# A change to a kernel

A Trainium2 kernel in Tile. Each change is traced through the code before it is run; then its result is given, and at the end why.

## The inputs

From the reference program:

~~~python
D_MODEL = 1024
BATCH = 1
SEQ = 512
DEPTH = 1
ATT_GROUPS = ((128, 1), (512, 4), (2048, 16))
ATT_HEADS_PER_GROUP = 4
ATT_HEADS = ATT_HEADS_PER_GROUP * len(ATT_GROUPS)
ATT_HEAD_DIM = 128
ATT_BLOCK = 128
ATT_W = ATT_HEADS * ATT_HEAD_DIM
ATT_OUT_W = ATT_HEADS_PER_GROUP * ATT_HEAD_DIM
RET_HEADS = 4
RET_QK_DIM = D_MODEL // RET_HEADS
RET_V_DIM = 2 * D_MODEL // RET_HEADS
RET_QK_W = RET_HEADS * RET_QK_DIM
RET_V_W = RET_HEADS * RET_V_DIM
RET_CHUNK = 128
D_FF = 4 * D_MODEL
IN_SPLITS = (ATT_W, ATT_W, ATT_W, RET_QK_W, RET_QK_W, RET_V_W, RET_V_W, D_MODEL, D_MODEL)
IN_W = sum(IN_SPLITS)
EPS = 1e-6
DEPTH_2 = 2
N_A_LAYERS = DEPTH_2 // 2
N_B_LAYERS = DEPTH_2 - N_A_LAYERS
EXPAND = 2
CONV_D = EXPAND * D_MODEL
CONV_WIDTH = 3
N_HEADS = 16
HEAD_DIM = D_MODEL // N_HEADS
N_KV_GROUPS = 4
HEADS_PER_GROUP = N_HEADS // N_KV_GROUPS
ATTN_D = N_HEADS * HEAD_DIM
KV_D = N_KV_GROUPS * HEAD_DIM
N_BRANCH = 3
N_KV_STREAMS = 6
ROT_DIM = HEAD_DIM // 4
N_LOCAL = 2
def setup_inputs(seed=0):
    out = dict(first_inputs(seed))
    for name, value in second_inputs(seed + 1).items():
        if name != "x":
            out[name + "_2"] = value
    return out
def setup_inputs(seed=0):
    import zlib
    import numpy as np
    out = dict(_drawn_inputs(seed))
    spreads = {}
    factors = {'norm1_g': 2.975,
     'q_norm_g': 8.0,
     'k_norm_g': 8.0,
     'ret_gn_g': 7.076,
     'ret_gn_b': 7.146,
     'norm2_g': 2.84,
     'a_norm_2': 21.392,
     'kv_norm_2': 64.0,
     'cmp_pos_k_2': 64.0,
     'cmp_w1_k_2': 27.696,
     'cmp_w2_k_2': 28.568,
     'cmp_pos_v_2': 124.109,
     'b_norm_2': 64.0,
     'final_norm_2': 162.093,
     'w_kv_2': 3.305,
     'cmp_w1_v_2': 8.0,
     'cmp_w2_v_2': 6.757,
     'b_w_in_2': 3.22,
     'b_w_out_2': 3.173}
    for name, (base, spread) in spreads.items():
        noise = np.random.default_rng([zlib.crc32(name.encode()), seed]).standard_normal(out[name].shape)
        drawn = base * np.exp(spread * noise) if base else spread * noise
        out[name] = jnp.asarray(drawn.astype(out[name].dtype))
    for name, factor in factors.items():
        out[name] = (out[name] * factor).astype(out[name].dtype)
    return out
~~~

## The kernel

This version passes the check below. Parts that the changes do not touch are left out, as marked.

~~~python
import math
from collections import deque
from contextlib import ExitStack
import numpy as np
import concourse.bass as bass
import concourse.tile as tile
from concourse import mybir
from concourse._compat import with_exitstack
from concourse.masks import make_identity
F32 = mybir.dt.float32
F32R = mybir.dt.float32r
BF16 = mybir.dt.bfloat16
I32 = mybir.dt.int32
AF = mybir.ActivationFunctionType
ALU = mybir.AluOpType
AX = mybir.AxisListType
PSUM = bass.MemoryType.PSUM
DRAM = bass.MemoryType.DRAM
S = 512
D = 1024
NEG = -1e30
EPS = 1e-6
RS = -1.0 / 8192
import os
RATE = (1.7, 1.7, 1.6, 2.4)
VEC = {}
for _n, _c in (
    ("norm1", 8), ("norm2", 8), ("anorm", 8), ("kvnorm", 8), ("bnorm", 8), ("qg", 12), ("kg", 12),
    ("rg", 16), ("rb", 16), ("conv", 48), ("posk", 16), ("posv", 16),
):
    VEC[_n] = (sum(v[1] for v in VEC.values()), _c)
NVEC = sum(v[1] for v in VEC.values())
class Weights:
    def __init__(self, nc, pool, ahead=1, ahead_dma=2):
        self.nc, self.pool = nc, pool
        self.plan, self.raws, self.ready = [], deque(), deque()
        self.n_dma = self.n_split = self.n_out = 0
        self.ahead, self.ahead_dma = ahead, ahead_dma
        self.todo, self.lazy, self.sub = deque(), False, nc.vector
    def _dma(self):
        w, k0, nk, cols, gain = self.plan[self.n_dma]
        n = sum(c for _, c in cols)
        kt = min(nk, 1024 // n)
        parts = []
        for j in range(0, nk, kt):
            raw = self.pool.tile([128, 1024], F32, tag="raw", name="raw", bufs=2)
            raw = raw[:, :kt * n].rearrange("p (k c) -> p k c", k=kt)
            o = 0
            for c0, c in cols:
                r0 = k0 + j * 128
                self.nc.sync.dma_start(
                    out=raw[:, :, o:o + c],
                    in_=w[r0:r0 + kt * 128, c0:c0 + c].rearrange("(k p) c -> p k c", p=128),
                )
                o += c
            parts.append((j, raw))
        self.raws.append((parts, kt, n, gain))
        self.n_dma += 1
    def _split(self):
# ... lines 60 to 62 left out
        for j, raw in parts:
            wh, wl = (
                self.pool.tile([128, 1024], F32R, tag=t, name=t, bufs=4)[:, :kt * n].rearrange(
                    "p (k c) -> p k c", k=kt) for t in ("wh", "wl"))
            def part(k, j=j, raw=raw, wh=wh, wl=wl):
                if gain is None:
                    nc.scalar.activation(wh[:, k], raw[:, k], AF.Copy)
                    self.sub.tensor_sub(wl[:, k], raw[:, k], wh[:, k].bitcast(F32))
                else:
                    gk = gain[:, j + k:j + k + 1]
                    nc.scalar.activation(wh[:, k], raw[:, k], AF.Copy, scale=gk)
                    nc.vector.scalar_tensor_tensor(
                        wl[:, k], raw[:, k], gk, wh[:, k].bitcast(F32), op0=ALU.mult, op1=ALU.subtract)
# ... lines 76 to 85 left out
    def step(self, n=1):
        for _ in range(n):
            if self.todo:
                self.todo.popleft()()
    def get(self):
        self.n_out += 1
        self.step(len(self.todo))
        while self.n_dma < min(self.n_out + self.ahead_dma, len(self.plan)):
            self._dma()
        while self.n_split < min(self.n_out + self.ahead, len(self.plan)):
            self._split()
        return self.ready.popleft()
@with_exitstack
def block_kernel(ctx, tc, I, out):
    nc = tc.nc
    V, A, G, PE = nc.vector, nc.scalar, nc.gpsimd, nc.tensor
    P = 128
    cp = ctx.enter_context(tc.tile_pool(name="cp", bufs=1))
    wp = ctx.enter_context(tc.tile_pool(name="wp", bufs=4))
    st = ctx.enter_context(tc.tile_pool(name="st", bufs=4))
    dr = ctx.enter_context(tc.tile_pool(name="dr", bufs=1, space=DRAM))
    psg = ctx.enter_context(tc.tile_pool(name="psg", bufs=4, space=PSUM))
    psa = ctx.enter_context(tc.tile_pool(name="psa", bufs=1, space=PSUM))
    xin = I["x"][0].rearrange("(t p) d -> p t d", p=P)
    vec = cp.tile([P, NVEC], F32, name="vec")
    A.dma_start(out=vec, in_=I["vecs"])
    ident = cp.tile([P, P], F32, name="ident")
    make_identity(nc, ident)
    def vcol(name, a=None, b=None):
        o, n = VEC[name]
        return vec[:, o + (a or 0):o + (n if b is None else b)]
    ws = Weights(nc, wp)
    bg = deque()
    def tick(n=1):
        for _ in range(n):
            while bg:
                try:
                    next(bg[0])
                    break
                except StopIteration:
                    bg.popleft()
    def finish(gen):
        while gen in bg:
            tick()
    def rsqrt(dst, src, n):
        a = st.tile([P, 24], F32, tag="rs_a", name="rs_a")[:, :n]
        V.tensor_single_scalar(a.bitcast(I32), src.bitcast(I32), 1, op=ALU.logical_shift_right)
        V.tensor_scalar(dst.bitcast(I32), a.bitcast(I32), -1, 0x5F3759DF, op0=ALU.mult, op1=ALU.add)
        for c in (1.0, -2.0, 16.0):
            if n == 1:
                V.scalar_tensor_tensor(a, dst, src, dst, op0=ALU.mult, op1=ALU.mult)
            else:
                V.tensor_mul(a, dst, dst)
                V.tensor_mul(a, a, src)
            V.scalar_tensor_tensor(dst, a, -3.0 * c * c, dst, op0=ALU.add, op1=ALU.mult)
    def mean_sq(src, junk):
        v = st.tile([P, 1], F32, tag="msq", name="msq")
        A.activation(junk, src, AF.Square, accum_out=v)
        V.tensor_scalar(v, v, 1.0 / D, EPS, op0=ALU.mult, op1=ALU.add)
        return v
    def split_T(dst_h, dst_l, t, src):
        for b in range(2):
            ps = psa.tile([P, 4, P], F32, tag="tr", name="tr", bufs=2)
            for k in range(4):
                PE.transpose(ps[:, k], src[:, (4 * b + k) * P:(4 * b + k + 1) * P], ident)
            oh = dst_h[:, 4 * b:4 * b + 4, t * P:(t + 1) * P]
            A.activation(oh, ps, AF.Copy)
            V.tensor_sub(dst_l[:, 4 * b:4 * b + 4, t * P:(t + 1) * P], ps, oh.bitcast(F32))
    def norm_T(dst_h, dst_l, t, src, xs):
        v = mean_sq(src, xs)
        r = st.tile([P, 1], F32, tag="rstd", name="rstd")
        rsqrt(r, v, 1)
        V.tensor_scalar(xs, src, r, RS, op0=ALU.mult, op1=ALU.mult)
        split_T(dst_h, dst_l, t, xs)
    def mm3(ps, lh, ll, rh, rl, start, stop):
        PE.matmul(ps, lh, rh, start=start, stop=False)
        PE.matmul(ps, lh, rl, start=False, stop=False)
        PE.matmul(ps, ll, rh, start=False, stop=stop)
    def gemm(xs_mode, xk, nu, evac, pace=1, halves=False):
        banks = [psg.tile([P, 512], F32, tag="g", name="g") for _ in range(4)]
        ww = [ws.get() for _ in range(nu)] if halves else None
        for q in range(2 if halves else 1):
            cols = slice(256 * q, 256 * q + 256) if halves else slice(0, 512)
            for u in range(nu):
                w = ww[u] if halves else ws.get()
                for i in range(4):
                    sl = slice(i * P, (i + 1) * P)
                    for k in range(4):
                        xh_, xl_ = xk(4 * u + k)
                        wh_, wl_ = w[k]
                        s0, s1 = u == 0 and k == 0, u == nu - 1 and k == 3
                        if xs_mode:
                            mm3(banks[i], xh_[:, sl], xl_[:, sl], wh_, wl_, s0, s1)
                        else:
                            mm3(banks[i][:, cols], wh_[:, sl], wl_[:, sl], xh_[:, cols], xl_[:, cols], s0, s1)
                    if u == nu - 1 and cols.stop == 512:
                        evac(i, banks[i])
                    tick(pace)
    jobs = []
    def job(units, fn):
        ws.plan.extend(units)
        jobs.append(fn)
    def U(w, k0, nk, cols, gain=None, per=4):
        return [(w, k0 + 128 * u, min(per, nk), cols, None if gain is None else vcol(gain, u, u + min(per, nk)))
                for u in range(0, nk, per)]
    xp = ctx.enter_context(tc.tile_pool(name="xp", bufs=1))
    def new_x():
        return (xp.tile([P, 8, S], F32R, tag="xh", name="xh"), xp.tile([P, 8, S], F32R, tag="xl", name="xl"))
    cur = {}
    def xk(k):
        return cur["x"][0][:, k], cur["x"][1][:, k]
    fa, fr = ExitStack(), ExitStack()
    rp = fr.enter_context(tc.tile_pool(name="rp", bufs=1))
    pa = fa.enter_context(tc.tile_pool(name="pa", bufs=1))
    def page(tag, bufs, dt=F32, shape=(P, 4, S)):
        return pa.tile(list(shape), dt, tag=tag, name=tag, bufs=bufs)
    w_in = I["w_in"][0]
    gq = cp.tile([P, 12], F32, name="gq")
    rg2 = cp.tile([P, 32], F32, name="rg2")
    def start():
        cur["x"] = new_x()
        xt = [page("rk", 2, shape=(P, 2, D)) for _ in range(2)]
        for t in range(4):
            nc.sync.dma_start(out=xt[t // 2][:, t % 2], in_=xin[:, t])
        for t in range(4):
            xs = page("tk", 2, shape=(P, D))
            norm_T(*cur["x"], t, xt[t // 2][:, t % 2], xs)
        V.tensor_mul(gq, vcol("qg"), vcol("kg"))
        V.tensor_scalar(gq, gq, 128.0 ** -0.5 * RS * RS, None, op0=ALU.mult)
        V.tensor_scalar(rg2[:, 0:16], vcol("rg"), 0.5 * RS, None, op0=ALU.mult)
        V.tensor_scalar(rg2[:, 16:32], vcol("rb"), 0.5, None, op0=ALU.mult)
    job([], start)
    at = {}
    vdram = {g: dr.tile([S, 512], F32, name=f"vdram{g}") for g in (1, 2)}
    sdram = dr.tile([S, 16], F32, name="sdram")
    wdram = dr.tile([S, 8], F32, name="wdram")
    st12 = cp.tile([P, 4, 16], F32, name="st12")
    st0 = cp.tile([P, 4, 8], F32, name="st0")
    w12 = cp.tile([P, 4, 8], F32, name="w12")
    w0 = cp.tile([P, 4, 4], F32, name="w0")
    def qk_block(g, which, col):
        def run():
            raw = page("rk", 2)
            ssq = st.tile([P, 16], F32, tag="ssq", name="ssq")
            at[which, g] = (raw, ssq)
            def evac(t, ps):
                A.activation(raw[:, t], ps, AF.Copy)
                sq = pa.tile([P, 4, P], F32, tag="s2", name="sq", bufs=8)
                A.activation(sq, ps.rearrange("p (h d) -> p h d", h=4), AF.Square)
                V.tensor_reduce(ssq[:, 4 * t:4 * t + 4], sq, axis=AX.X, op=ALU.add)
            gemm(True, xk, 2, evac, 2)
        job(U(w_in, 0, 8, [(col + g * 512, 512)], "norm1"), run)
    def v_block(g):
        def run():
            vp_ = page("v", 1)
            at["v", g] = vp_
            vd = vdram.get(g)
            def evac(t, ps):
                if g == 0:
                    A.activation(vp_[:, t], ps, AF.Copy)
                else:
                    tmp = pa.tile([P, 512], F32, tag="s2", name="vtmp", bufs=8)
                    A.activation(tmp, ps, AF.Copy)
                    G.dma_start(out=vd[t * P:(t + 1) * P, :], in_=tmp)
            gemm(True, xk, 2, evac, 2)
            if g:
                G.dma_start(out=vp_, in_=vd.rearrange("(a r) f -> a r f", r=4))
            bg.append(attn(g))
        job(U(w_in, 0, 8, [(3072 + g * 512, 512)], "norm1"), run)
    def s2(shape, name, dt=F32):
        return pa.tile(shape, dt, tag="s2", name=name, bufs=8)
    def attn(g):
        tab = pa.tile([P, 4, 256], F32, tag="tab", name="tab", bufs=1)
        n = 256 if g == 0 else 128
        nc.sync.dma_start(out=tab[:, :, :n], in_=I[f"c_alibi{g}"])
        T = {}
        for which in "kq":
            raw, ssq = at.pop((which, g))
            r = st.tile([P, 16], F32, tag="rk16", name="rk16")
# ... lines 265 to 271 left out
            for h in range(4):
                ps = psa.tile([P, 4, P], F32, tag="tr", name="tr", bufs=2)
# ... lines 274 to 288 left out
        for r in range(4):
# ... lines 290 to 298 left out
            for h0 in range(0, 4, hp):
                ps = psa.tile([P, hp, nk * P], F32, tag="s", name="s")
                for h in range(h0, h0 + hp):
                    PE.matmul(ps[:, h - h0], qT[:, h, r * P:(r + 1) * P], kT[:, h, k0:k0 + nk * P],
                              start=True, stop=True)
                b = s2([P, hp, nk * P], "sb")
                V.tensor_tensor(b, ps, tab[:, h0:h0 + hp, n - nk * P:n], op=ALU.add)
                V.tensor_reduce(negm[:, h0:h0 + hp], b, axis=AX.X, op=ALU.max, negate=True)
                for h in range(h0, h0 + hp):
                    A.activation(b[:, h - h0], b[:, h - h0], AF.Exp, bias=negm[:, h:h + 1],
                                 accum_out=den[:, h:h + 1])
                sb.append(b)
                yield
            po = psa.tile([P, 512], F32, tag="o", name="o")
            for kb in range(nk):
                ps = psa.tile([P, 4, P], F32, tag="tr", name="tr", bufs=2)
                for h in range(4):
                    PE.transpose(ps[:, h], sb[h // hp][:, h % hp, kb * P:(kb + 1) * P], ident)
                pt = s2([P, 4, P], "pt")
                V.tensor_copy(pt, ps)
                for h in range(4):
                    PE.matmul(po[:, h * P:(h + 1) * P], pt[:, h], vv[:, k0 // P + kb, h * P:(h + 1) * P],
                              start=kb == 0 and h == 0, stop=kb == nk - 1 and h == 3, skip_group_check=True)
                yield
            A.activation(oo[:, r], po, AF.Copy)
        if g == 2:
            G.dma_start(out=sdram.rearrange("(a r) s -> a r s", r=4), in_=st12)
    def merge():
        sn = cp.tile([P, 4, 16], F32, name="sn")
        G.dma_start(out=sn, in_=sdram.rearrange("(t p) s -> p t s", p=P))
        wn = cp.tile([P, 4, 8], F32, name="wn")
        e = cp.tile([P, 3, 4, 4], F32, name="e3")
        f = cp.tile([P, 4, 4, 4], F32, name="f3")
        nm = [st0[:, :, 0:4], sn[:, :, 0:4], sn[:, :, 8:12]]
        dn = [st0[:, :, 4:8], sn[:, :, 4:8], sn[:, :, 12:16]]
        low = f[:, 3]
        V.tensor_tensor(low, nm[0], nm[1], op=ALU.min)
        V.tensor_tensor(low, low, nm[2], op=ALU.min)
        for g in range(3):
            V.tensor_tensor(e[:, g], low, nm[g], op=ALU.subtract)
        A.activation(e, e, AF.Exp)
        for g in range(3):
            V.tensor_tensor(f[:, g], e[:, g], dn[g], op=ALU.mult)
        V.tensor_tensor(low, f[:, 0], f[:, 1], op=ALU.add)
        V.tensor_tensor(low, low, f[:, 2], op=ALU.add)
        V.reciprocal(low, low)
        V.tensor_tensor(w0, e[:, 0], low, op=ALU.mult)
        V.tensor_tensor(wn[:, :, 0:4], e[:, 1], low, op=ALU.mult)
        V.tensor_tensor(wn[:, :, 4:8], e[:, 2], low, op=ALU.mult)
        G.dma_start(out=wdram.rearrange("(t p) s -> p t s", p=P), in_=wn)
        G.dma_start(out=w12, in_=wdram.rearrange("(a r) s -> a r s", r=4))
        yield
        o0, o1, o2 = (at.pop(("o", g)) for g in range(3))
        oa = page("v", 1)
        oah, oal = page("tk", 2, F32R), page("tk", 2, F32R)
        at["oa"] = (oah, oal)
        for r in range(4):
            a = o1[:, r].rearrange("p (h d) -> p h d", h=4)
            b = o2[:, r].rearrange("p (h d) -> p h d", h=4)
            V.tensor_tensor(a, a, w12[:, r, 0:4, None].to_broadcast([P, 4, P]), op=ALU.mult)
            G.tensor_tensor(b, b, w12[:, r, 4:8, None].to_broadcast([P, 4, P]), op=ALU.mult)
            V.tensor_tensor(a, a, b, op=ALU.add)
            ps = psa.tile([P, 4, P], F32, tag="tr", name="tr", bufs=2)
            for h in range(4):
                PE.transpose(ps[:, h], o1[:, r, h * P:(h + 1) * P], ident)
            A.activation(oa.rearrange("p h (a r) -> p r h a", r=4)[:, r], ps, AF.Copy)
            yield
        for i in range(4):
            a = o0[:, i].rearrange("p (h d) -> p h d", h=4)
            V.tensor_tensor(a, a, w0[:, i, :, None].to_broadcast([P, 4, P]), op=ALU.mult)
            ps = psa.tile([P, 4, P], F32, tag="tr", name="tr", bufs=2)
            for h in range(4):
                PE.transpose(ps[:, h], o0[:, i, h * P:(h + 1) * P], ident)
            sl = slice(i * P, (i + 1) * P)
            V.tensor_tensor(oa[:, :, sl], ps, oa[:, :, sl], op=ALU.add)
            A.activation(oah[:, :, sl], oa[:, :, sl], AF.Copy)
            V.tensor_sub(oal[:, :, sl], oa[:, :, sl], oah[:, :, sl].bitcast(F32))
            yield
# ... lines 377 to 380 left out
    def merge_start():
        at["gen"] = merge()
        bg.append(at["gen"])
    job([], merge_start)
    ya = {}
    def gate_a(cb):
        def run():
            y = page("y", 2)
            ya[cb] = y
            gemm(False, xk, 2, lambda i, ps: A.activation(y[:, i], ps, AF.Tanh, scale=0.5), 2)
        job(U(w_in, 0, 8, [(10752 + cb * 512, 512)], "norm1"), run)
    def proj_a(cb):
        def run():
            finish(at["gen"])
            oah, oal = at["oa"]
            y = ya[cb]
            gemm(False, lambda k: (oah[:, k], oal[:, k]), 1,
                 lambda i, ps: V.scalar_tensor_tensor(y[:, i], y[:, i], 1.0, ps, op0=ALU.add, op1=ALU.mult))
        job(U(I["w_proj_a"][0], 0, 4, [(cb * 512, 512)]), run)
    bacc = rp.tile([P, 8, S], F32, tag="res", name="bacc")
    rt = {}
    def split2(hi, lo, ps):
        A.activation(hi, ps, AF.Copy)
        V.tensor_sub(lo, ps, hi.bitcast(F32))
    def ret_qk(h):
        def run():
            hi, lo = page("rk", 2, F32R), page("rk", 2, F32R)
            rt["qk", h] = (hi, lo)
            gemm(False, xk, 2, lambda i, ps: split2(hi[:, i], lo[:, i], ps))
        job(U(w_in, 0, 8, [(4608 + h * 256, 256), (5632 + h * 256, 256)], "norm1"), run)
    def ret_v(h):
        def run():
            hi, lo = page("tk", 2, F32R), page("tk", 2, F32R)
            rt["v", h] = (hi, lo)
            gemm(True, xk, 2, lambda i, ps: split2(hi[:, i], lo[:, i], ps))
            rt["gen", h] = ret(h)
            bg.append(rt["gen", h])
        job(U(w_in, 0, 8, [(6656 + h * 512, 512)], "norm1"), run)
    def ret(h):
        qh, ql = rt.pop(("qk", h))
        vh, vl = rt.pop(("v", h))
        dec = pa.tile([P, 4, 256], F32, tag="tab", name="dec", bufs=1).rearrange("p a b -> p (a b)")[:, :512]
# ... lines 423 to 425 left out
        for i in range(4):
            n = S - i * P
            ps = psa.tile([P, 512], F32, tag="s", name="s")[:, :n]
# ... lines 429 to 442 left out
        on = page("v", 1)
        for t in range(4):
            ps = psa.tile([P, 512], F32, tag="os"[t % 2], name="o")
# ... lines 446 to 448 left out
            bs = st.tile([P, 6], F32, tag="bs", name="bs")
            mv = st.tile([P, 2], F32, tag="mv", name="mv")
            V.bn_stats(bs, ps)
            V.bn_aggr(mv, bs)
            rs = st.tile([P, 1], F32, tag="rs", name="rs")
# ... lines 454 to 467 left out
        for f in range(4):
            ps = psa.tile([P, 4, P], F32, tag="tr", name="tr", bufs=2)
# ... lines 470 to 479 left out
    def ret_g(h):
        def run():
            sg = page("o", 3)
            def evac(i, ps):
                A.activation(sg[:, i], ps, AF.Tanh, scale=0.5)
                V.scalar_tensor_tensor(sg[:, i], sg[:, i], 1.0, ps, op0=ALU.add, op1=ALU.mult)
            gemm(False, xk, 2, evac)
            rt["sg", h] = sg
        job(U(w_in, 0, 8, [(8704 + h * 512, 512)], "norm1"), run)
    def proj_b(h):
        def run(cb):
            finish(rt["gen", h])
            oh, ol = rt["o", h]
            def evac(i, ps):
                dst = bacc[:, 4 * cb + i]
                if h == 0:
                    A.activation(dst, ps, AF.Copy)
                else:
                    V.tensor_tensor(dst, ps, dst, op=ALU.add)
                if h == 3 and cb == 0:
                    blend(0, i, rt["th"][:, i])
            gemm(False, lambda k: (oh[:, k], ol[:, k]), 1, evac)
            rt["pb"] = 2 * h + cb
# ... lines 503 to 516 left out
    def gate_b(cb):
        def run():
            if cb == 0:
                th = rt["th"] = page("rk", 2)
                gemm(False, xk, 2, lambda i, ps: A.activation(th[:, i], ps, AF.Tanh, scale=0.5))
                return
            def evac(i, ps):
                t = s2([P, 512], "tb")
                A.activation(t, ps, AF.Tanh, scale=0.5)
                blend(1, i, t)
            gemm(False, xk, 2, evac)
        job(U(w_in, 0, 8, [(11776 + cb * 512, 512)], "norm1"), run)
    def blend(cb, i, t):
        if i == 0:
            ya["hl", cb] = [page(*(("tk", 2), ("o", 3))[cb], F32R) for _ in range(2)]
        hi, lo = ya["hl", cb]
        V.scalar_tensor_tensor(t, t, 1.0, bacc[:, 4 * cb + i], op0=ALU.add, op1=ALU.mult)
        V.tensor_tensor(t, t, ya[cb][:, i], op=ALU.add)
        A.activation(hi[:, i], t, AF.Copy)
        V.tensor_sub(lo[:, i], t, hi[:, i].bitcast(F32))
# ... lines 537 to 539 left out
    def w_out(cb):
        def run():
            if cb == 0:
                cur["res"] = rp.tile([P, 4, D], F32, tag="res", name="res")
                for t in range(4):
                    nc.scalar.dma_start(out=cur["res"][:, t], in_=xin[:, t])
            def evac(t, ps):
                dst = cur["res"][:, t, cb * 512:(cb + 1) * 512]
                V.scalar_tensor_tensor(dst, ps, 0.5, dst, op0=ALU.mult, op1=ALU.add)
                if cb == 1:
                    if t == 0:
                        cur["x"] = new_x()
                    split_T(*cur["x"], t, cur["res"][:, t])
            def yk(k):
                hi, lo = ya["hl", k // 4]
                return hi[:, k % 4], lo[:, k % 4]
            gemm(True, yk, 2, evac)
# ... lines 557 to 561 left out
    def ffn_start():
        fa.close()
        ff["p"] = fb.enter_context(tc.tile_pool(name="pb", bufs=1))
        r2 = st.tile([P, 4], F32, tag="r2", name="r2")
        for t in range(4):
            v = mean_sq(cur["res"][:, t], ff["p"].tile([P, D], F32, tag="xs", name="xs", bufs=2))
            V.reciprocal(r2[:, t:t + 1], v)
        ff["r2"] = r2
    job([], ffn_start)
    def up(b):
        def run():
            hi = ff["p"].tile([P, 4, S], F32R, tag="hh", name="hh", bufs=4)
            lo = ff["p"].tile([P, 4, S], F32R, tag="hl", name="hl", bufs=4)
            ff[b] = (hi, lo)
            def evac(i, ps):
                r = ff["p"].tile([P, S], F32, tag="r", name="r", bufs=3)
                A.activation(r, ps, AF.Relu)
                G.tensor_mul(r, r, r)
                A.activation(hi[:, i], r, AF.Copy)
                V.tensor_sub(lo[:, i], r, hi[:, i].bitcast(F32))
            gemm(False, xk, 2, evac, halves=b == 0)
        job(U(I["w_up"][0], 0, 8, [(b * 512, 512)], "norm2"), run)
    def down(q, cb):
        def run():
            def hk(k):
                hi, lo = ff[2 * q + k // 4]
                return hi[:, k % 4], lo[:, k % 4]
            def evac(t, ps):
                dst = cur["res"][:, t, cb * 512:(cb + 1) * 512]
                V.scalar_tensor_tensor(dst, ps, ff["r2"][:, t:t + 1], dst, op0=ALU.mult, op1=ALU.add)
                if q == 3 and cb == 1:
                    if t == 0:
                        cur["x"] = new_x()
                    norm_T(*cur["x"], t, cur["res"][:, t], ff["p"].tile([P, D], F32, tag="xs", name="xs", bufs=2))
            gemm(True, hk, 2, evac)
# ... lines 597 to 604 left out
    hdram = dr.tile([S, D], F32, name="hdram")
    def conv_start():
        fb.close()
        cv["p"] = fc.enter_context(tc.tile_pool(name="pc", bufs=1))
    job([], conv_start)
    a_in, a_out = I["a_w_in_2"][0], I["a_w_out_2"][0]
    def conv_blocks(j):
        def c_run():
            c = cv["p"].tile([P, 4, S], F32, tag="c", name="c", bufs=2)
            cv["c"] = c
            gemm(False, xk, 2, lambda i, ps: A.activation(c[:, i], ps, AF.Copy), halves=j == 0)
        def u_run():
            c = cv["c"]
            def evac(i, ps):
                vp_ = cv["p"].tile([P, S + 2], F32, tag="vp", name="vp", bufs=2)
                G.memset(vp_[:, 0:2], 0.0)
                V.tensor_mul(vp_[:, 2:], ps, c[:, i])
                o = VEC["conv"][0] + 4 * j + i
                A.activation(c[:, i], vp_[:, 2:], AF.Copy, scale=vec[:, o + 32:o + 33])
                V.scalar_tensor_tensor(c[:, i], vp_[:, 1:S + 1], vec[:, o + 16:o + 17], c[:, i],
                                       op0=ALU.mult, op1=ALU.add)
                V.scalar_tensor_tensor(c[:, i], vp_[:, 0:S], vec[:, o:o + 1], c[:, i], op0=ALU.mult, op1=ALU.add)
            gemm(False, xk, 2, evac)
        def z_run():
            c = cv["c"]
            def evac(i, ps):
                s = cv["p"].tile([P, S], F32, tag="s", name="s", bufs=2)
                A.activation(s, ps, AF.Tanh, scale=0.5)
                V.scalar_tensor_tensor(s, s, 1.0, ps, op0=ALU.add, op1=ALU.mult)
                G.tensor_mul(c[:, i], c[:, i], s)
            gemm(False, xk, 2, evac)
        def b_run():
            c = cv["c"]
            hi = cv["p"].tile([P, 4, S], F32R, tag="yh", name="yh", bufs=2)
            lo = cv["p"].tile([P, 4, S], F32R, tag="yl", name="yl", bufs=2)
            cv["y", j] = (hi, lo)
            def evac(i, ps):
                V.tensor_mul(c[:, i], ps, c[:, i])
                A.activation(hi[:, i], c[:, i], AF.Copy)
                V.tensor_sub(lo[:, i], c[:, i], hi[:, i].bitcast(F32))
            gemm(False, xk, 2, evac)
        for o, fn in ((2048, c_run), (4096, u_run), (6144, z_run), (0, b_run)):
            job(U(a_in, 0, 8, [(o + j * 512, 512)], "anorm"), fn)
    def conv_out(j, cb):
        def run():
            hi, lo = cv["y", j]
            def evac(t, ps):
                dst = cur["res"][:, t, cb * 512:(cb + 1) * 512]
                V.scalar_tensor_tensor(dst, ps, 0.5, dst, op0=ALU.mult, op1=ALU.add)
                if j == 3 and cb == 1:
                    if t == 0:
                        cur["x"] = new_x()
                    norm_T(*cur["x"], t, cur["res"][:, t], cv["p"].tile([P, D], F32, tag="xs", name="xs", bufs=2))
                    nc.scalar.dma_start(out=hdram[t * P:(t + 1) * P, :], in_=cur["res"][:, t])
            gemm(True, lambda k: (hi[:, k], lo[:, k]), 1, evac)
# ... lines 660 to 666 left out
    n_ = {}
    def nsa_start():
        fc.close()
        fr.close()
        n_["p"] = fd.enter_context(tc.tile_pool(name="pd", bufs=1))
        cm = n_["cmask"] = n_["p"].tile([P, 4, 32], F32, name="cmask")
        rp_ = n_["rope"] = n_["p"].tile([P, 4, 32], F32, name="rope")
        mk = n_["mask"] = n_["p"].tile([P, P], BF16, name="mask")
        ib = n_["ib"] = n_["p"].tile([P, P], BF16, name="ib")
# ... lines 676 to 682 left out
        n_["v"] = n_["p"].tile([P, 4, 2, 4, P], F32R, name="v")
        load_w1("k")
    def t8(name, shape, dt=F32):
        return n_["p"].tile(list(shape), dt, tag="t8", name=name, bufs=8)
    def t4(name, shape, dt=F32):
        return n_["p"].tile(list(shape), dt, tag="t4", name=name, bufs=3)
    def sm(name, shape, dt=F32):
        return n_["p"].tile(list(shape), dt, tag="p", name=name, bufs=8)
    def ms(name, shape, dt=F32):
        return n_["p"].tile(list(shape), dt, tag="ms", name=name, bufs=3)
    def load_w1(nm):
        n_["w1", nm] = []
        for o in range(2):
            w = t8("w1", (P, 8, 256))
            n_["w1", nm].append(w)
            nc.scalar.dma_start(out=w, in_=I[f"cmp_w1_{nm}_2"][o * D:(o + 1) * D, :].rearrange("(i p) h -> p i h", p=P))
    job([], nsa_start)
    w_kv, b_in, b_out = I["w_kv_2"], I["b_w_in_2"][0], I["b_w_out_2"][0]
    def kc_run():
        ev = n_["ev"] = t8("ev", (P, 2, 4, 256))
        def evac(i, ps):
            src = ps.rearrange("p (m two) -> p two m", two=2)
            for e in range(2):
                for o in range(2):
                    dst = ev[64 * o:64 * o + 64, i // 2, 2 * (i % 2) + e]
                    (A.copy if o else V.tensor_copy)(dst, src[64 * e:64 * e + 64, o])
        gemm(False, xk, 2, evac, halves=True)
        bg.append(compress())
    def compress():
        ev = n_["ev"]
        kc = n_["kc"] = n_["p"].tile([P, 4, 2, 32], F32R, name="kc")
        vc = n_["vc"] = n_["p"].tile([P, 4, 2, P], F32, name="vc")
        V.memset(kc.bitcast(F32), 0.0)
        G.memset(vc, 0.0)
        for kv, nm in enumerate("kv"):
            w1 = n_.pop(("w1", nm))
            w2 = ms("w2", (P, 2, P))
            src = I[f"cmp_w2_{nm}_2"].rearrange("(i p) d -> p i d", p=P)
            for o in range(2 - kv):
                nc.scalar.dma_start(out=w2[:, :, 64 * o:64 * o + 64], in_=src)
            ph = psa.tile([P, 2, 124], F32, tag="o", name="ph")
            for i in range(16):
                m = sm("m", (P, 4, 31))
                view = ev[:, kv].rearrange("p g (n e) -> p g e n", e=8)
                V.tensor_scalar(m, view[:, :, i % 8, i // 8:i // 8 + 31], vcol("posk" if kv == 0 else "posv", i, i + 1),
                                None, op0=ALU.add)
                for hf in range(2):
                    PE.matmul(ph[:, hf], w1[i // 8][:, i % 8, hf * P:(hf + 1) * P], m.rearrange("p g n -> p (g n)"),
                              start=i == 0 and hf == 0, stop=i == 15 and hf == 1, skip_group_check=True)
                if i % 2:
                    yield
                if i == 7 and kv == 0:
                    load_w1("v")
            a, b = sm("ga", (P, 2, 124)), sm("gb", (P, 2, 124))
            A.activation(a, ph, AF.Square)
            V.tensor_scalar(a, a, 0.044715, 1.0, op0=ALU.mult, op1=ALU.add)
            V.tensor_mul(a, a, ph)
            A.activation(b, a, AF.Tanh, scale=math.sqrt(2.0 / math.pi))
            V.scalar_tensor_tensor(a, b, 1.0, ph, op0=ALU.add, op1=ALU.mult)
            yield
            if kv == 0:
                pk = psa.tile([P, 4, 31], F32, tag="o", name="pk")
                for hf in range(2):
                    PE.matmul(pk.rearrange("p g n -> p (g n)"), w2[:, hf], a[:, hf], start=hf == 0, stop=hf == 1)
                A.activation(kc[:, :, 0, :31], pk, AF.Copy, scale=0.5)
                V.scalar_tensor_tensor(kc[:, :, 1, :31], pk, 0.5, kc[:, :, 0, :31].bitcast(F32),
                                       op0=ALU.mult, op1=ALU.subtract)
            else:
                pv = psa.tile([P, 4, 64], F32, tag="o", name="pv")
                for g in range(4):
                    for hf in range(2):
                        PE.matmul(pv[:31, g], a[:, hf, 31 * g:31 * g + 31], w2[:, hf, :64],
                                  start=hf == 0, stop=hf == 1)
                for h in range(4):
                    dst = vc[32 * h:32 * h + 31, :, h // 2, 64 * (h % 2):64 * (h % 2) + 64]
                    if h == 1:
                        A.activation(dst, pv[:31], AF.Copy, scale=0.5)
                    else:
                        V.tensor_scalar(dst, pv[:31], 0.5, None, op0=ALU.mult)
            yield
    def rope(x, t, nh):
        ab = ms("rab", (P, 2, nh, 16))
        a, b = ab[:, 0], ab[:, 1]
        cs = n_["rope"][:, t, None, 0:16].to_broadcast([P, nh, 16])
        sn = n_["rope"][:, t, None, 16:32].to_broadcast([P, nh, 16])
        G.tensor_tensor(a, x[:, :, 0:16], cs, op=ALU.mult)
        G.tensor_tensor(b[:, :, 0:8], x[:, :, 8:16], sn[:, :, 0:8], op=ALU.mult)
        G.tensor_tensor(b[:, :, 8:16], x[:, :, 0:8], sn[:, :, 8:16], op=ALU.mult)
        G.tensor_tensor(x[:, :, 0:16], a, b, op=ALU.add)
    def kv_block(s, pace):
        def run():
            def evac(t, ps):
                k = n_["kr"][:, t, s]
                A.activation(k, ps[:, 0:256], AF.Copy)
                v = ps[:, 256:512].rearrange("p (g d) -> p g d", g=4)
                vh = n_["v"][:, t, s, :, 0:64]
                A.activation(vh, v, AF.Copy)
                V.tensor_sub(n_["v"][:, t, s, :, 64:128], v, vh.bitcast(F32))
                rope(k.rearrange("p (g d) -> p g d", g=4), t, 4)
            gemm(True, xk, 2, evac, pace)
        job(U(w_kv, 0, 8, [(512 + 512 * s, 512)], "kvnorm"), run)
    def gates_run():
        ps = psg.tile([P, 512], F32, tag="g", name="pgate")
# ... lines 786 to 792 left out
        def rest():
            pt = psa.tile([P, 4, 48], F32, tag="tr", name="trg", bufs=2)
            for t in range(4):
                PE.transpose(pt[:, t], gt[:, t * P:(t + 1) * P], ident[:48, :48])
            gates = n_["gates"] = n_["p"].tile([P, 4, 48], F32, name="gates")
            V.tensor_scalar(gates, pt, 1.0, None, op0=ALU.add)
            yield
        bg.append(rest())
        bg.append(cmp_all(0))
    def gate3(t, h0, nh, b):
        return n_["gates"][:, t].rearrange("p (h b) -> p h b", b=3)[:, h0:h0 + nh, b]
    def q_split(dst, ps):
        for o in range(2):
            src = ps[64 * o:64 * o + 64]
            A.activation(dst[o][0:64], src, AF.Copy)
            V.tensor_sub(dst[o][64:128], src, dst[o][0:64].bitcast(F32))
    def q_run():
        n_["q", 0] = t8("q0", (P, 4, 512))
        gemm(True, xk, 2, lambda t, ps: A.activation(n_["q", 0][:, t], ps, AF.Copy, scale=0.125), 2)
    def qT(ps, g, pr, ts):
        for i, t in enumerate(ts):
            PE.transpose(ps[:, i], n_["q", g // 2][:, t, (2 * (g % 2) + pr) * P:(2 * (g % 2) + pr + 1) * P], ident)
    def cmp_all(cb):
        if cb == 0:
            n_["pct"] = t8("pct", (P, 4, 4, P))
        done = None
        for t in range(4):
            qu = []
            for gg in range(2):
                pq = psa.tile([P, 2, P], F32, tag="tr", name="trq", bufs=2)
                for pr in range(2):
                    qT(pq[:, pr:pr + 1], 2 * cb + gg, pr, [t])
                qu.append(ms("qu", (P, 4, P), F32R))
                q_split([qu[gg][:, o::2] for o in range(2)], pq)
            yield
            if done:
                done()
            ps = psg.tile([P, 8, 2, 32], F32, tag="g", name="sc")
            for gg in range(2):
                for h in range(4):
                    PE.matmul(ps[:, 4 * gg + h].rearrange("p j n -> p (j n)"), qu[gg][:, h],
                              n_["kc"][:, 2 * cb + gg].rearrange("p j n -> p (j n)"), start=True, stop=True)
            p = n_["p"].tile([P, 8, 32], F32, tag="pc", name="pc", bufs=1)
            m = st.tile([P, 8], F32, tag="cm", name="cm")
            d = st.tile([P, 8], F32, tag="cd", name="cd")
            V.tensor_tensor(p, ps[:, :, 1], n_["cmask"][:, t, None, :].to_broadcast([P, 8, 32]), op=ALU.add)
            V.tensor_tensor(p, ps[:, :, 0], p, op=ALU.add)
            V.tensor_reduce(m, p, axis=AX.X, op=ALU.max)
            V.tensor_scalar(m, m, -1e29, None, op0=ALU.max)
            V.tensor_tensor(p, p, m[:, :, None].to_broadcast([P, 8, 32]), op=ALU.subtract)
            A.activation(p, p, AF.Exp)
            yield
            V.tensor_reduce(d, p, axis=AX.X, op=ALU.add)
            V.tensor_scalar(d, d, 1e-30, None, op0=ALU.max)
            V.reciprocal(d, d)
            V.tensor_tensor(d, d, gate3(t, 8 * cb, 8, 0), op=ALU.mult)
            V.tensor_tensor(p, p, d[:, :, None].to_broadcast([P, 8, 32]), op=ALU.mult)
            rope(n_["q", cb][:, t].rearrange("p (h d) -> p h d", h=8), t, 8)
            def done(t=t, p=p):
                pt = psa.tile([P, 2, P], F32, tag="tr", name="trc", bufs=2)
                for gg in range(2):
                    PE.transpose(pt[:, gg], p[:, 4 * gg:4 * gg + 4].rearrange("p h n -> p (h n)"), ident)
                A.copy(n_["pct"][:, t, 2 * cb:2 * cb + 2], pt)
            yield
        done()
    def z_evac(sz, ps):
        A.activation(sz, ps, AF.Tanh, scale=0.5)
        V.scalar_tensor_tensor(sz, sz, 1.0, ps, op0=ALU.add, op1=ALU.mult)
    def z_run():
        for b in range(2):
            n_["sz", b] = t4("sz", (P, 2, S))
        gemm(False, xk, 2, lambda i, ps: z_evac(n_["sz", i // 2][:, i % 2], ps))
    job(U(w_kv, 0, 8, [(0, 512)], "kvnorm"), kc_run)
    job(U(b_in, 0, 8, [(0, 512)], "bnorm"), q_run)
    job(U(b_in, 0, 8, [(1024, 128)], "bnorm"), gates_run)
    kv_block(0, 1)
    kv_block(1, 1)
    job(U(b_in, 0, 8, [(1072, 512)], "bnorm"), z_run)
    def q_fill():
        n_["q", 1] = t8("q1", (P, 4, 512))
        for b in range(2):
            w = ws.get()
            for t in range(4):
                ps = psg.tile([P, 256], F32, tag="g", name="pq")
                for k in range(8):
                    xh_, xl_ = xk(k)
                    sl = slice(t * P, (t + 1) * P)
                    mm3(ps, xh_[:, sl], xl_[:, sl], w[k][0], w[k][1], k == 0, k == 7)
                    if k % 2 and k < 7:
                        yield
                A.activation(n_["q", 1][:, t, b * 256:(b + 1) * 256], ps, AF.Copy, scale=0.125)
                yield
    def z_fill():
        for b in range(2, 4):
            n_["sz", b] = t4("sz", (P, 2, S))
            w = ws.get()
            for f in range(2):
                ps = psg.tile([P, 512], F32, tag="g", name="pz")
                for k in range(8):
                    xh_, xl_ = xk(k)
                    sl = slice(f * P, (f + 1) * P)
                    mm3(ps, w[k][0][:, sl], w[k][1][:, sl], xh_, xl_, k == 0, k == 7)
                    if k < 7:
                        yield
                z_evac(n_["sz", b][:, f], ps)
                yield
    def bo_tile(t, cb, w, kk):
        while any((k // 2, t) not in ydone for k in kk):
            yield
        ps = psg.tile([P, 512], F32, tag="g", name="pbo")
        for i, (k, (wh_, wl_)) in enumerate(zip(kk, w)):
            y = n_["y", k // 2][:, :, k % 2, t * P:(t + 1) * P]
            mm3(ps, y[:, 0], y[:, 1], wh_, wl_, i == 0, i == len(kk) - 1)
            if i < len(kk) - 1:
                yield
        dst = cur["res"][:, t, cb * 512:(cb + 1) * 512]
        V.scalar_tensor_tensor(dst, ps, 0.25, dst, op0=ALU.mult, op1=ALU.add)
        yield
    def bo_fill():
        for cb in range(2):
            w = ws.get()
            for t in (3, 2, 1, 0):
                yield from bo_tile(t, cb, w, range(4))
    ydone = set()
    def bo_last():
# ... lines 918 to 926 left out
        for t in (3, 2, 1, 0):
            o = t4("o", (P, D))
            src = cur["res"][:, t]
            v = st.tile([P, 2], F32, tag="fsq", name="fsq")
# ... lines 931 to 938 left out
            r = st.tile([P, 1], F32, tag="rstd", name="rstd")
# ... lines 940 to 948 left out
    def k_build(g, s):
        if s == 0:
            n_["kh"] = t8("kh", (P, 2, 2, S), F32R)
        kh = n_["kh"]
        k2 = ms("k2", (P, 4, 2, 64))
        G.tensor_copy(k2, n_["kr"][:, :, s, None, g * 64:(g + 1) * 64].to_broadcast([P, 4, 2, 64]))
        ps = psa.tile([P, 4, P], F32, tag="tr", name="trk", bufs=2)
        for t in range(4):
            PE.transpose(ps[:, t], k2[:, t].rearrange("p a b -> p (a b)"), ident)
        ps = ps.rearrange("p t c -> p (t c)")
        A.activation(kh[:, 0, s], ps, AF.Copy)
        V.tensor_sub(kh[:, 1, s], ps, kh[:, 0, s].bitcast(F32))
    def q_build(g, pr):
        if pr == 0:
            n_["qs"] = t8("qs", (P, 4, S), F32R)
        qs = n_["qs"]
        ps = psa.tile([P, 4, P], F32, tag="tr", name="trq", bufs=2)
        qT(ps, g, pr, range(4))
        q_split([qs[:, 2 * pr + o] for o in range(2)], ps.rearrange("p t c -> p (t c)"))
# ... lines 968 to 970 left out
    def width(t):
        return 4 >> (0, 1, 2, 2)[t]
    def s_stream():
        for i, (g, t, s) in enumerate(units):
# ... lines 975 to 986 left out
            m = st.tile([P, 4], F32, tag="am", name="am")
            d = st.tile([P, 4], F32, tag="ad", name="ad")
            pp = at_[i] = []
            for h0 in range(0, 4, hp):
                yield 1
                ps = psg.tile([P, hp, n], F32, tag="g", name="ps")
# ... lines 993 to 1003 left out
            def scale(i=i, pp=pp, d=d, g=g, t=t, s=s, n=n):
                at_["scaled"] = i
                V.reciprocal(d, d)
                V.tensor_tensor(d, d, gate3(t, 4 * g, 4, 1 + s), op=ALU.mult)
                for h in range(4):
                    if h == 1:
                        A.activation(pp[h], pp[h], AF.Copy, scale=d[:, h:h + 1])
                    else:
                        G.tensor_tensor(pp[h], pp[h], d[:, h:h + 1].to_broadcast([P, n]), op=ALU.mult)
            later.append(scale)
    steps = [(i, kb) for i, (g, t, s) in enumerate(units) for kb in range(t + 1)]
    def pT(j):
# ... lines 1016 to 1019 left out
        tr = psa.tile([P, 4, P], F32, tag="tr", name="trp", bufs=2)
        for h in range(4):
            PE.transpose(tr[:, 2 * (h % 2) + h // 2], pp[h][:, kb * P:(kb + 1) * P], ident)
        ph = n_["p"].tile([P, 4, P], F32R, tag="ph", name="ph", bufs=2)
        pl = n_["p"].tile([P, 4, P], F32R, tag="pl", name="pl", bufs=2)
# ... lines 1025 to 1028 left out
    def pv(j, ph, pl):
# ... lines 1030 to 1032 left out
        if s == 0 and kb == 0:
            n_["po"] = psa.tile([P, 2, 2, P], F32, tag="so"[t % 2], name="po")
        po = n_["po"]
        for c, x in enumerate((ph, pl)):
            PE.matmul(po.rearrange("p a b c -> p (a b c)"), v[:, kb, s, g], x.rearrange("p a b -> p (a b)"),
                      start=s == 0 and kb == 0 and c == 0, stop=s == 1 and kb == t and c == 1, skip_group_check=True)
        if s == 0 and kb == 0:
            for pr in range(2):
                for o in range(2):
                    PE.matmul(po[64 * o:64 * o + 64, o, pr], n_["vc"][:, g, pr, 64 * o:64 * o + 64],
                              n_["pct"][:, t, g], start=False, stop=False, skip_group_check=True)
        if s == 1 and kb == t:
            later.append(lambda: y_1(g, t, po))
    def y_1(g, t, po):
        sl = slice(t * P, (t + 1) * P)
        yh, yl = n_["y", g][:, 0, :, sl], n_["y", g][:, 1, :, sl]
        y = ms("y", (P, 2, P))
        for o in range(2):
            A.copy(y[64 * o:64 * o + 64], po[64 - 64 * o:128 - 64 * o, o])
        def y_2():
            for o in range(2):
                own = slice(64 * o, 64 * o + 64)
                V.tensor_tensor(y[own], y[own], po[own, o], op=ALU.add)
            V.tensor_tensor(y, y, n_["sz", g][:, :, sl], op=ALU.mult)
            A.activation(yh, y, AF.Copy)
            def y_3():
                V.tensor_sub(yl, y, yh.bitcast(F32))
                ydone.add((g, t))
            later.append(y_3)
        later.append(y_2)
    def nsa_attn():
        while bg:
            tick()
        ws.lazy, ws.sub = True, G
        fill = deque()
        ss = s_stream()
        want = [next(ss)]
        def s_next(n):
            for _ in range(n):
                if want[0] is None or at_["live"] + want[0] > 8:
                    return
                at_["live"] += want[0]
                want[0] = next(ss, None)
        def more(n=1):
            for _ in range(n):
                while fill:
                    try:
                        next(fill[0])
                        break
                    except StopIteration:
                        fill.popleft()
        def deferred():
            for _ in range(len(later)):
                later.popleft()()
        def enter(g):
            while fill:
                more()
            if g == 0:
                fill.append(q_fill())
            if g == 1:
                bg.append(cmp_all(1))
                fill.append(z_fill())
            if g == 2:
                n_["x2"] = new_x()
                r = cur["res"] = n_["x2"][1].bitcast(F32).rearrange("p k s -> p (k s)").rearrange(
                    "p (t d) -> p t d", t=4)
                for t in range(4):
                    nc.scalar.dma_start(out=r[:, t], in_=hdram[t * P:(t + 1) * P, :])
                fill.append(bo_fill())
            if g == 3:
                fill.append(bo_last())
            if g < 2:
                n_["y", g] = t8("y", (P, 2, 2, S), F32R)
            else:
                n_["y", g] = n_["x2"][0][:, 4 * (g - 2):4 * (g - 1)].rearrange("p (a b) c -> p a b c", a=2)
        enter(0)
        for _ in range(9):
            s_next(2)
            more()
            deferred()
        nxt, g0, acc = None, 0, 0.0
        for j in range(len(steps)):
# ... lines 1115 to 1130 left out
            tick()
            acc += RATE[g]
            more(int(acc))
            acc -= int(acc)
            pv(j, cur_[0], cur_[1])
        while later:
            deferred()
        while fill:
            more()
    us = []
    for b in range(2):
        us += U(b_in, 0, 8, [(512 + b * 256, 256)], "bnorm", 8)
    for b in range(2, 4):
        us += U(b_in, 0, 8, [(1072 + b * 256, 256)], "bnorm", 8)
    for k0, nk in ((0, 4), (4, 2), (6, 2)):
        for cb in range(2):
            us += U(b_out, k0 * P, nk, [(cb * 512, 512)], None, nk)
    job(us, nsa_attn)
    for fn in jobs:
        fn()
# ... lines 1151 to 1182 left out
_INS = [
# ... lines 1184 to 1186 left out
def _cols(a):
    return np.ascontiguousarray(a).reshape(-1, 128).T
def _arrays(inputs):
    a = {n: np.ascontiguousarray(inputs[n]) for n in _INS}
    a["vecs"] = np.ascontiguousarray(np.concatenate([
        _cols(inputs["norm1_g"]), _cols(inputs["norm2_g"]), _cols(inputs["a_norm_2"]), _cols(inputs["kv_norm_2"]),
        _cols(inputs["b_norm_2"]), _cols(inputs["q_norm_g"]), _cols(inputs["k_norm_g"]),
        _cols(inputs["ret_gn_g"]), _cols(inputs["ret_gn_b"]), _cols(inputs["a_conv_w_2"]),
        _cols(inputs["cmp_pos_k_2"]), _cols(inputs["cmp_pos_v_2"])], axis=1))
    a.update(_constants())
    return a
def build(nc, arrays):
    I = {n: nc.dram_tensor(f"in_{n}", a.shape, mybir.dt.from_np(a.dtype), kind="ExternalInput").ap()
         for n, a in arrays.items()}
    out = nc.dram_tensor("out_0", (1, S, D), F32, kind="ExternalOutput").ap()
    with tile.TileContext(nc) as tc:
        block_kernel(tc, I, out)
def kernel(**inputs):
    import concourse.bacc as bacc
    from concourse.bass_utils import run_bass_kernel_spmd
    nc = bacc.Bacc("TRN2", target_bir_lowering=False, num_devices=1)
    arrays = _arrays(inputs)
    build(nc, arrays)
    r = run_bass_kernel_spmd(nc, [{f"in_{n}": a for n, a in arrays.items()}], core_ids=[0])
    return r.results[0]["out_0"]
~~~

## The check

Each version is built for the chip and then run in the instruction-level simulator with its race detector on. The run must end, and the outputs must be finite and agree with the reference within bounds. A version can fail by a data race, a semaphore race, a deadlock, NaN or inf, wrong values, a read of memory that it has not written, or a refusal by the build. The simulator fills memory that was never written with NaN and refuses most reads of bytes that still belong to an earlier tile. Tile gives a tile its slot at its first write; tiles of one tag take their slots in the order in which the code first writes them, while other ready work may be reordered; a deadlock over slots is found when the kernel is built. The race detector takes semaphore waits and drains, with what follows from them, as order. Queue order serves between TensorE's matmuls and transposes, except in the row-tile case below; on another engine it does not order a compute instruction's write after an earlier compute instruction's read, whatever the distance. It also counts as data races, when nothing orders them, two engines on one PSUM bank and 32-partition quadrant, reads included; two matmuls from different row tiles of one tiling mode into one bank and quadrant; and two Pool instructions in which different Q7 cores both read or both write the same 16 partitions, the cores being counted from each operand's start partition. A wait on an engine's compute instruction covers its earlier compute instructions. Most reads of SBUF or PSUM bytes last written under another tensor's name are refused, padding included.

## Change 1, to the kernel above

~~~diff
--- before.py
+++ after.py
@@ -43,7 +43,7 @@
         kt = min(nk, 1024 // n)
         parts = []
         for j in range(0, nk, kt):
-            raw = self.pool.tile([128, 1024], F32, tag="raw", name="raw", bufs=2)
+            raw = self.pool.tile([128, 1024], F32, tag="raw", name="raw", bufs=3)
             raw = raw[:, :kt * n].rearrange("p (k c) -> p k c", k=kt)
             o = 0
             for c0, c in cols:
@@ -200,8 +200,8 @@
     def page(tag, bufs, dt=F32, shape=(P, 4, S)):
         return pa.tile(list(shape), dt, tag=tag, name=tag, bufs=bufs)
     w_in = I["w_in"][0]
-    gq = cp.tile([P, 12], F32, name="gq")
-    rg2 = cp.tile([P, 32], F32, name="rg2")
+    gq = pa.tile([P, 12], F32, name="gq")
+    rg2 = pa.tile([P, 32], F32, name="rg2")
     def start():
         cur["x"] = new_x()
         xt = [page("rk", 2, shape=(P, 2, D)) for _ in range(2)]
@@ -219,10 +219,10 @@
     vdram = {g: dr.tile([S, 512], F32, name=f"vdram{g}") for g in (1, 2)}
     sdram = dr.tile([S, 16], F32, name="sdram")
     wdram = dr.tile([S, 8], F32, name="wdram")
-    st12 = cp.tile([P, 4, 16], F32, name="st12")
-    st0 = cp.tile([P, 4, 8], F32, name="st0")
-    w12 = cp.tile([P, 4, 8], F32, name="w12")
-    w0 = cp.tile([P, 4, 4], F32, name="w0")
+    st12 = pa.tile([P, 4, 16], F32, name="st12")
+    st0 = pa.tile([P, 4, 8], F32, name="st0")
+    w12 = pa.tile([P, 4, 8], F32, name="w12")
+    w0 = pa.tile([P, 4, 4], F32, name="w0")
     def qk_block(g, which, col):
         def run():
             raw = page("rk", 2)
@@ -324,11 +324,11 @@
         if g == 2:
             G.dma_start(out=sdram.rearrange("(a r) s -> a r s", r=4), in_=st12)
     def merge():
-        sn = cp.tile([P, 4, 16], F32, name="sn")
+        sn = pa.tile([P, 4, 16], F32, name="sn")
         G.dma_start(out=sn, in_=sdram.rearrange("(t p) s -> p t s", p=P))
-        wn = cp.tile([P, 4, 8], F32, name="wn")
-        e = cp.tile([P, 3, 4, 4], F32, name="e3")
-        f = cp.tile([P, 4, 4, 4], F32, name="f3")
+        wn = pa.tile([P, 4, 8], F32, name="wn")
+        e = pa.tile([P, 3, 4, 4], F32, name="e3")
+        f = pa.tile([P, 4, 4, 4], F32, name="f3")
         nm = [st0[:, :, 0:4], sn[:, :, 0:4], sn[:, :, 8:12]]
         dn = [st0[:, :, 4:8], sn[:, :, 4:8], sn[:, :, 12:16]]
         low = f[:, 3]
@@ -711,7 +711,7 @@
     def compress():
         ev = n_["ev"]
         kc = n_["kc"] = n_["p"].tile([P, 4, 2, 32], F32R, name="kc")
-        vc = n_["vc"] = n_["p"].tile([P, 4, 2, P], F32, name="vc")
+        vc = n_["vc"] = n_["p"].tile([P, 4, 64], F32, name="vc")
         V.memset(kc.bitcast(F32), 0.0)
         G.memset(vc, 0.0)
         for kv, nm in enumerate("kv"):
@@ -754,7 +754,7 @@
                         PE.matmul(pv[:31, g], a[:, hf, 31 * g:31 * g + 31], w2[:, hf, :64],
                                   start=hf == 0, stop=hf == 1)
                 for h in range(4):
-                    dst = vc[32 * h:32 * h + 31, :, h // 2, 64 * (h % 2):64 * (h % 2) + 64]
+                    dst = vc[32 * h:32 * h + 31]
                     if h == 1:
                         A.activation(dst, pv[:31], AF.Copy, scale=0.5)
                     else:
@@ -1039,8 +1039,9 @@
         if s == 0 and kb == 0:
             for pr in range(2):
                 for o in range(2):
-                    PE.matmul(po[64 * o:64 * o + 64, o, pr], n_["vc"][:, g, pr, 64 * o:64 * o + 64],
-                              n_["pct"][:, t, g], start=False, stop=False, skip_group_check=True)
+                    rows = slice(64 * pr + 32 * o, 64 * pr + 32 * o + 32)
+                    PE.matmul(po[64 * o:64 * o + 64, o, pr], n_["vc"][rows, g], n_["pct"][rows, t, g],
+                              start=False, stop=False, skip_group_check=True)
         if s == 1 and kb == t:
             later.append(lambda: y_1(g, t, po))
     def y_1(g, t, po):
~~~

### Trace

1. The hunks, in order.
- `_dma`: tag "raw" in `wp` goes from `bufs=2` to `bufs=3`, one more [128, 1024] fp32 slot.
- `gq`, `rg2`: pool `cp` to pool `pa`.
- `st12`, `st0`, `w12`, `w0`: `cp` to `pa`.
- `merge`: `sn`, `wn`, `e3`, `f3`: `cp` to `pa`.
- `compress`: `vc` shrinks from [P, 4, 2, P] to [P, 4, 64].
- `compress`: the four writes of `pv[:31]` go to `vc[32 * h:32 * h + 31]`.
- `pv`: the four compressed-branch matmuls into `po` (PSUM tags "s"/"o") now read 32 partitions `rows` of `vc` and `pct` instead of all 128.

2. Space. The third "raw" slot adds 1024 × 4 = 4096 bytes per partition in every phase, since `wp` lives for the whole kernel. The moved tiles hold 48 + 128 + 256 + 128 + 128 + 64 + 256 + 128 + 192 + 256 = 1584 bytes before padding. They leave `cp` and enter `pa`, so the first phase gains nothing from the move and grows by 4096.

First phase: `wp` 3×4096 + 8×4096 = 45056; `xp` 32768; `rp` "res" 16384; `pa` "rk" 16384, "tk" 16384, "v" 8192, "s2" 8×2048 = 16384, "tab" 4096, "y" 16384, "o" 24576, together 102400; moved tiles 1584; `cp` 184×4 + 512 = 1248. Sum 199440, plus the small `st` tiles and padding. The Trainium skill, "SBUF — State Buffer", gives about 208 KiB (212992 bytes) usable, about 13 KB above this sum.

In the last phase `vc` falls from 4×2×128×4 = 4096 to 4×64×4 = 1024 bytes. With the 1584 freed from `cp`, 4656 bytes are returned against 4096 added, so that phase shrinks. The middle phases hold "hh"/"hl" 65536 plus small tags, or "c"/"yh"/"yl" 49152 plus small tags, well under `pa`'s 102400. Tiles in left-out lines are not counted.

3. Do the moved tiles outlive `pa`? `fa.close()` is the first line of `ffn_start`. `gq` and `rg2` are written in `start`; `st0`, `st12` belong to `attn`, and `st0` is read in `merge` too; `w0`, `w12`, `sn`, `wn`, `e`, `f` are written and read in `merge`, which `proj_a` drains with `finish(at["gen"])`. No printed line after `ffn_start` names any of them. The reads of `gq` and `rg2` are left out. `pa` is entered without `bufs`; each moved tile has its own name and is created once, so one slot each suffices.

4. A third "raw" slot only loosens the wait of `_dma` on the split of an earlier part; the order of first writes is unchanged. No slot cycle can come from it.

5. New `vc` writes. h = 0, 1, 2, 3 give partitions 0-30, 32-62, 64-94, 96-126, free shape [4, 64], equal to `pv[:31]` of shape [31, 4, 64]. Start partitions are the same as before. Partitions 31, 63, 95, 127 are covered by `G.memset(vc, 0.0)` under the name `vc`, so a 32-row read meets only written bytes. The writers are unchanged: ScalarE for h = 1, VectorE otherwise, same source bank.

6. Values of the new matmuls. `pct[:, t, g]` is the transpose of `p[:, 4 * gg:4 * gg + 4]` rearranged "p (h n)", so partition 32h + n holds head h, block n. The old `vc[:, g, pr, 64*o:64*o+64]` was nonzero only in rows of head h with h // 2 = pr, h % 2 = o, that is rows from 32(2pr + o) = 64pr + 32o. The new `rows = slice(64 * pr + 32 * o, 64 * pr + 32 * o + 32)` picks exactly those rows. Row n = 31 multiplies a zero row of `vc`. The sums are the same as before.

7. Shapes and tile positions. lhsT is `vc[rows, g]`, [32, 64]; rhs is `pct[rows, t, g]`, [32, 128]; output `po[64*o:64*o+64, o, pr]` is [64, 128]. Both operands start at the same partition. The four trips:
- pr 0, o 0: rows 0-31, output partitions 0-63, columns 0-127.
- pr 0, o 1: rows 32-63, output partitions 64-127, columns 256-383.
- pr 1, o 0: rows 64-95, output partitions 0-63, columns 128-255.
- pr 1, o 1: rows 96-127, output partitions 64-127, columns 384-511.

The Trainium skill, "TensorE: Matmul & The Clock Gate", allows row starts 0/32/64/96 taken from the operands' start partition, so these are four different row tiles, each with K = 32, M = 64. All operands are fp32, SBUF in, PSUM out.

8. Which bank do they write? `po = psa.tile([P, 2, 2, P], F32, ...)` is 512 fp32 = 2048 bytes per partition, one bank. All four matmuls land in it. Trips 1 and 3 both write quadrants 0 and 1, from row tiles 0 and 64. Trips 2 and 4 both write quadrants 2 and 3, from row tiles 32 and 96. Before the change all four read partitions 0-127, a single row tile, and queue order served.

9. Does anything order trip 3 after trip 1? The four matmuls are traced back to back on TensorE with no other instruction between them in the `for pr`/`for o` loops. Trip 2 lies between, but it is another matmul and carries no wait on trip 1's completion. Its inputs `vc` and `pct` were finished long before, in `compress` and `cmp_all`, so any wait on them says nothing about trip 1. Tile gives two TensorE instructions on one tile queue order only, and the check excludes queue order across row tiles. The Trainium skill, "PSUM — Partial Sum Buffer", states that different row tiles may not write one bank at once, that software must synchronise them, and that disjoint columns do not help: the measured result was error 1004 at four or more columns. These write 128 columns. Both pairs share one tiling mode, one bank and the same quadrants: a race as the check defines it.

10. When is it met? The condition `s == 0 and kb == 0` holds at the start of each (g, t) accumulation, so the first such `pv` call in `nsa_attn` contains the pair. The list `units` is left out, but `steps` starts each unit at kb = 0 and `po` is allocated only under that same condition, so the branch runs.

11. Accumulation bits. The first full matmul has `start=True` and writes all 512 columns on all 128 partitions, setting every bit; the four small ones add with `start=False`. Nothing is wrong there apart from the ordering in step 9.

12. Weighing. Space appears to fit in every phase, the pool moves stay within `pa`'s life, and `vc` is fully written with equal arithmetic. The one fault found is the unordered pair of matmuls from row tiles 0 and 64 (and 32 and 96) into the same bank and quadrants of `po`, present on every schedule. A build refusal for space in unseen tiles would come earlier but is not supported by the printed sums. The run is expected to stop with a data race on `po` in `pv`.

Verdict before the run: it fails with a data race (chance of passing: 8 in 100).

### Result

The version failed with a data race.

~~~text
PsumBankConflict: PSUM bank conflict (core 0): PE WRITE(po_13484) and the earlier PE WRITE(po_13484) both use PSUM bank 7, partitions 0-31, and nothing orders them: the earlier instruction is PE instruction #8278 and engine PE is only synchronized with PE instructions through #8264. PSUM collision: two Tensor Engine matmuls from different row tiles (stationary operands at SBUF partitions 0 and 64, tiling mode 32x64) write the same PSUM bank quadrant (partitions 0-63 and 0-63) without ordering. The PE array runs different row tiles of one tiling mode concurrently; on trn2 this is NRT error 1004 (PSUM_COLLISION) at 4 or more fp32 columns per matmul and silently wrong sums at 1-2 columns.
Prior Instruction I-13487 :  PE Matmult out=[dt.float32@po_13484_set:[[512, 64], [1, 128]]] in=[dt.float32@pct_12730_set+1536:[[2048, 32], [1, 128]], dt.float32@vc_12268_set:[[256, 32], [1, 64]]] start_tensor_calc=False stop_tensor_calc=False tile_size=(32, 64) tile_position=(0, 0) 
Current Instruction I-13489 :  PE Matmult out=[dt.float32@po_13484_set+128:[[512, 64], [1, 128]]] in=[dt.float32@pct_12730_set+132608:[[2048, 32], [1, 128]], dt.float32@vc_12268_set+16384:[[256, 32], [1, 64]]] start_tensor_calc=False stop_tensor_calc=False tile_size=(32, 64) tile_position=(64, 0) 
~~~

## Trying a fix

Step 9 found it. I-13487 reads `vc` and `pct` from partition 0, I-13489 from 64; both write bank 7, partitions 0-63. PE #8278 lies past the synchronized #8264. Each `po` half needs one row tile, so heads are regrouped by `o`.

~~~diff
--- before.py
+++ after.py
@@ -227,5 +227,5 @@
         def run():
             raw = page("rk", 2)
-            ssq = st.tile([P, 16], F32, tag="ssq", name="ssq")
+            ssq = pa.tile([P, 16], F32, tag="ssq", name="ssq", bufs=4)
             at[which, g] = (raw, ssq)
             def evac(t, ps):
@@ -262,5 +262,5 @@
         for which in "kq":
             raw, ssq = at.pop((which, g))
-            r = st.tile([P, 16], F32, tag="rk16", name="rk16")
+            r = pa.tile([P, 16], F32, tag="rk16", name="rk16", bufs=4)
             V.tensor_scalar(ssq, ssq, 1.0 / 128, EPS, op0=ALU.mult, op1=ALU.add)
             rsqrt(r, ssq, 16)
@@ -712,5 +712,5 @@
         ev = n_["ev"]
         kc = n_["kc"] = n_["p"].tile([P, 4, 2, 32], F32R, name="kc")
-        vc = n_["vc"] = n_["p"].tile([P, 4, 64], F32, name="vc")
+        vc = n_["vc"] = n_["p"].tile([P, 4, 2, 64], F32, name="vc")
         V.memset(kc.bitcast(F32), 0.0)
         G.memset(vc, 0.0)
@@ -755,5 +755,5 @@
                                   start=hf == 0, stop=hf == 1)
                 for h in range(4):
-                    dst = vc[32 * h:32 * h + 31]
+                    dst = vc[32 * h:32 * h + 31, :, h % 2]
                     if h == 1:
                         A.activation(dst, pv[:31], AF.Copy, scale=0.5)
@@ -824,5 +824,5 @@
                     qT(pq[:, pr:pr + 1], 2 * cb + gg, pr, [t])
                 qu.append(ms("qu", (P, 4, P), F32R))
-                q_split([qu[gg][:, o::2] for o in range(2)], pq)
+                q_split([qu[gg][:, 2 * o:2 * o + 2] for o in range(2)], pq)
             yield
             if done:
@@ -846,5 +846,8 @@
             V.tensor_scalar(d, d, 1e-30, None, op0=ALU.max)
             V.reciprocal(d, d)
-            V.tensor_tensor(d, d, gate3(t, 8 * cb, 8, 0), op=ALU.mult)
+            dv = d.rearrange("p (g o r) -> p g r o", g=2, o=2)
+            gv = gate3(t, 8 * cb, 8, 0).rearrange("p (g r o) -> p g r o", g=2, r=2)
+            for o in range(2):
+                V.tensor_tensor(dv[:, :, :, o], dv[:, :, :, o], gv[:, :, :, o], op=ALU.mult)
             V.tensor_tensor(p, p, d[:, :, None].to_broadcast([P, 8, 32]), op=ALU.mult)
             rope(n_["q", cb][:, t].rearrange("p (h d) -> p h d", h=8), t, 8)
@@ -1040,6 +1043,6 @@
             for pr in range(2):
                 for o in range(2):
-                    rows = slice(64 * pr + 32 * o, 64 * pr + 32 * o + 32)
-                    PE.matmul(po[64 * o:64 * o + 64, o, pr], n_["vc"][rows, g], n_["pct"][rows, t, g],
+                    rows = slice(64 * o, 64 * o + 64)
+                    PE.matmul(po[64 * o:64 * o + 64, o, pr], n_["vc"][rows, g, pr], n_["pct"][rows, t, g],
                               start=False, stop=False, skip_group_check=True)
         if s == 1 and kb == t:
~~~

Row tile 0 now writes only partitions 0-63 and row tile 64 only 64-127. Zero rows of `vc` remove the other head, and the gates follow the new head order. `vc` takes 2048 bytes, half its old size; moving `ssq` and `rk16` into `pa` frees 512 more late, so the last phase stays just under the passing version's total. The risks are unseen uses of the head order and the strided gate views. Chance of passing: 87 in 100.

The patched version passed the check.

The run confirms the patch under the check; it was not run on a chip. It cures the fault: `po[64 * o:64 * o + 64, o, pr]` now takes its row tile from `o` alone, without an added wait. It gives up part of the shrink, `vc` being 2048 bytes instead of 1024. No run tested the `ssq` and `rk16` moves alone. "Row tile 0 now writes only partitions 0-63" holds for the four compressed matmuls.

## Why change 1 failed

The rule comes from the message and from the page that step 9 names: different row tiles of one tiling mode run concurrently, so software must order them or keep them out of one bank and quadrant. At 128 columns a chip would be harmed too, with error 1004. Before the change all four matmuls read 128 partitions, one row tile, where queue order served, and the memset zeros cancelled the other heads.

The trace in hindsight. Step 9 decided it, on steps 7 and 8. Two steps hold false words. Step 2: "`cp` 184×4 + 512 = 1248"; `NVEC` is 40 + 24 + 32 + 48 + 32 = 176, giving 1216 and a sum of 199408, not 199440. Step 3: "`pa` is entered without `bufs`"; the line has `bufs=1`. Steps 2, 3 and 10 rested partly on left-out lines. The first run reaching `pv` settles that the failing version fits and that the branch runs. The message does not report the pair from row tiles 32 and 96; the patched version has neither pair. The equal sums of step 6 were never compared for the failing layout; the passing run compares those of the regrouped heads.

To carry over. When a change slices matmul operands to fewer than 128 partitions at different start partitions, list each matmul's row tile, PSUM bank and quadrants. Two row tiles of one tiling mode writing one bank and quadrant need a wait or an explicit drain between them, or separate banks or quadrants, even on disjoint columns.
